# A change to a kernel

A Trainium2 kernel in raw Bass. Each change is traced through the code before it is run; then its result is given, and at the end why.

## The inputs

From the reference program:

~~~python
D_MODEL = 1024
BATCH = 1
SEQ = 256
DEPTH = 2
NORM_EPS = 1e-6
GLA_HEADS = 4
GLA_DV = D_MODEL // 8
GLA_DK = GLA_DV // 2
GLA_LOWRANK = 16
GLA_TAU = 16.0
GLA_CHUNK = 64
NSA_HEADS = 8
NSA_KV_GROUPS = 2
NSA_HEAD_DIM = D_MODEL // 16
CMP_BLOCK = 32
CMP_STRIDE = 16
CMP_HIDDEN = 4 * NSA_HEAD_DIM
SEL_BLOCK = 64
N_SELECT = 8
WINDOW = 512
Q_BLOCK = 128
D_INNER = 2 * D_MODEL
SSM_HEAD_DIM = 64
SSM_HEADS = D_INNER // SSM_HEAD_DIM
SSM_GROUPS = 4
SSM_STATE = 128
CONV_K = 4
SSM_CHUNK = 64
CONV_CH = D_INNER + 2 * SSM_GROUPS * SSM_STATE
FFN_DENSE = ((8 * D_MODEL // 3 + 127) // 128) * 128
N_EXPERTS = 8
TOP_K = 2
FFN_EXPERT = 7 * D_MODEL // 2
N_EVEN = (DEPTH + 1) // 2
N_ODD = DEPTH // 2
HYB_SPLITS = (GLA_HEADS * GLA_DK, GLA_HEADS * GLA_DK, GLA_HEADS * GLA_DV, GLA_LOWRANK, GLA_HEADS * GLA_DV,
              NSA_HEADS * NSA_HEAD_DIM, 6 * NSA_KV_GROUPS * NSA_HEAD_DIM, 3 * NSA_HEADS)
HYB_IN = sum(HYB_SPLITS)
SSM_SPLITS = (D_INNER, CONV_CH, SSM_HEADS)
def setup_inputs(seed=0):
    out = dict(first_inputs(seed))
    for name, value in second_inputs(seed + 1).items():
        if name != "x":
            out[name + "_2"] = value
    return out
def setup_inputs(seed=0):
    import zlib
    import numpy as np
    out = dict(_drawn_inputs(seed))
    spreads = {}
    factors = {'gla_gk_bias': 5.297,
     'nsa_cmp_pe': 4.675,
     'ssm_conv_b': 4.262,
     'ssm_d': 2.986,
     'pre_norm_gain_2': 2.835,
     'post_norm_gain_2': 3.711,
     'b_ada_2': 2.973}
    for name, (base, spread) in spreads.items():
        noise = np.random.default_rng([zlib.crc32(name.encode()), seed]).standard_normal(out[name].shape)
        drawn = base * np.exp(spread * noise) if base else spread * noise
        out[name] = __import__('jax').numpy.asarray(drawn.astype(out[name].dtype))
    for name, factor in factors.items():
        out[name] = (out[name] * factor).astype(out[name].dtype)
    return out
~~~

## The kernel

This version passes the check below. Parts that the changes do not touch are left out, as marked.

~~~python
import math
import numpy as np
import concourse.bass as bass
from concourse import mybir
from contextlib import ExitStack
F32 = mybir.dt.float32
F32R = mybir.dt.float32r
I32 = mybir.dt.int32
ALU = mybir.AluOpType
ACT = mybir.ActivationFunctionType
AX = mybir.AxisListType
D = 1024
T = 256
NT = 2
KD = 8
EPS = 1e-6
# ... lines 17 to 19 left out
HALF = 2048
# ... lines 21 to 37 left out
    at, out = 0, {}
# ... lines 39 to 46 left out
    at, out = 0, {}
# ... lines 48 to 53 left out
class Program:
# ... lines 55 to 76 left out
    def put(self, name, build, waits, signal=True):
        if signal:
            self.count[name] += 1
        self.queue[name].append((flat(waits), build, (self.sem[name], 1) if signal else None))
# ... lines 81 to 83 left out
    def dve(self, build, *waits):
        return self.put("vector", build, waits)
# ... lines 86 to 89 left out
    def dma(self, name, channel, out, in_, *waits):
        channel[1] += 16
        self.queue[name].append((flat(waits), lambda e: e.dma_start(out, in_), (channel[0], 16)))
# ... lines 93 to 95 left out
    def fence(self):
        marks = [(self.sem[n], self.count[n]) for n in self.NAMES[:4]]
        for n in self.NAMES[:4]:
            self.queue[n].append((flat(marks), None, None))
        return marks
# ... lines 101 to 133 left out
class Slots:
    def __init__(self, bufs):
        self.bufs, self.last, self.at = bufs, [[] for _ in bufs], 0
    def take(self):
        i = self.at % len(self.bufs)
        self.at += 1
        return i, self.bufs[i], self.last[i]
    def give(self, i, *tokens):
        self.last[i] = list(tokens)
class Ring:
    def __init__(self, P, slots, order):
        self.P, self.slots, self.order = P, slots, order
        self.asked, self.ready = [], {}
# ... lines 147 to 154 left out
        src, width = self.order[n]
        self.ready[n] = self.P.dma("sync", self.chan[i], self.slots[i][:, 0:width], src, after)
    def next(self, src, width=HALF):
        n = len(self.asked)
        self.asked.append((src, width))
        return n, self.slots[n % len(self.slots)], self.ready.get(n)
    def done(self, n, *tokens):
        self.load(n + len(self.slots), list(tokens))
class Split:
    def __init__(self, P, ring, high, low, order):
        self.P, self.ring, self.high, self.low, self.order = P, ring, high, low, order
        self.asked, self.ready, self.free = [], {}, [None] * len(high)
        self.made, self.raw, self.first = 0, None, []
    def make(self, src, width, part):
        P, i = self.P, self.made % len(self.high)
# ... lines 170 to 180 left out
        self.ready[self.made] = [a, b]
        self.made += 1
    def next(self, src, width, part):
        m = len(self.asked)
        self.asked.append((src, width, part))
        if self.order is None:
            self.make(src, width, part)
        elif m == 0:
            for k in range(len(self.high)):
                self.make(*self.order[k])
        i = m % len(self.high)
        return m, (self.high[i][:, 0:width // 2], self.low[i][:, 0:width // 2]), self.ready[m]
    def done(self, m, *tokens):
        self.free[m % len(self.high)] = list(tokens)
        if self.order is not None and m + len(self.high) < len(self.order):
            self.make(*self.order[m + len(self.high)])
class Reload:
    def __init__(self, P, slots):
        self.P, self.slots, self.n = P, slots, 0
        self.chan = [P.channel(f"s_r{i}") for i in range(len(slots))]
        self.free = [None for _ in slots]
    def next(self, src, width=HALF):
        i = self.n % len(self.slots)
        self.n += 1
        return i, self.slots[i], self.P.dma("sync", self.chan[i], self.slots[i][:, 0:width], src, self.free[i])
    def done(self, i, *tokens):
        self.free[i] = list(tokens)
# ... lines 208 to 215 left out
def build_model(nc, d, out, ctx):
    CL, CW = const_layout()
# ... lines 218 to 223 left out
    X = sb("X", [128, NT, D])
# ... lines 225 to 233 left out
    st = sb("st", [128, 64])
# ... lines 235 to 243 left out
    def schedule(pairs, order):
        P = Program(nc, ctx, sems)
        def C(name):
            a, w = CL[name]
            return cst[:, a:a + w]
        def V(name):
            a, w = PL[name]
            return par[:, a:a + w]
# ... lines 252 to 257 left out
            def get(self, *shape):
                n = int(np.prod(shape))
                assert self.at + n <= ARENA, (self.at, n)
                ap = arena[:, self.at:self.at + n]
                self.at += n
                if len(shape) == 2:
                    ap = ap.rearrange("p (a b) -> p a b", b=shape[1])
                elif len(shape) == 3:
                    ap = ap.rearrange("p (a b c) -> p a b c", b=shape[1], c=shape[2])
                return ap
        AR = Arena()
        head = P.dma("sync", P.channel("s_head"), par[:, :], d["par"])
        ring = Ring(P, ring_mem, order)
        split = Split(P, ring, split_hi, split_lo, pairs)
        first = P.channel("s_first")
        for dst, src in ((X[:, :, :], d["x"].rearrange("(t p) n -> p t n", p=128)), (cst[:, :], d["cst"]), (small[:, :], d["small"]),
                         (postok[:, :], d["pos"]), (d_dtw[:, :, :], d["dtw"])):
# ... lines 275 to 279 left out
        cmp2 = small[:, 0:256].rearrange("p (j h n) -> p j h n", j=2, h=2)
        gkup = small[0:16, 256:512]
        rows32 = small[:, 512:608].rearrange("p (a n) -> p a n", a=3)
        PB = Slots(banks)
# ... lines 284 to 292 left out
        def copy_on(which, out_, in_, *waits):
            if which == 0:
                return P.dve(lambda e: e.tensor_copy(out_, in_), *waits)
            return P.act(lambda e: e.activation(out_, in_, ACT.Copy), *waits)
        def tt(out_, a, b, op, *waits):
            return P.dve(lambda e: e.tensor_tensor(out_, a, b, op), *waits)
        def stt(out_, a, s, b, op0, op1, *waits):
            return P.dve(lambda e: e.scalar_tensor_tensor(out=out_, in0=a, scalar=s, in1=b, op0=op0, op1=op1), *waits)
        def ts(out_, a, s1, s2, op0, op1, *waits):
            if op1 is None:
                return P.dve(lambda e: e.tensor_scalar(out_, a, s1, None, op0), *waits)
            return P.dve(lambda e: e.tensor_scalar(out_, a, s1, s2, op0, op1), *waits)
        def recip(out_, a, *waits):
            return P.dve(lambda e: e.reciprocal(out_, a), *waits)
        def actf(out_, in_, f, *waits, bias=0.0, scale=1.0, accum=None):
            if accum is None:
                return P.act(lambda e: e.activation(out_, in_, f, bias=bias, scale=scale), *waits)
            return P.act(lambda e: e.activation(out_, in_, f, bias=bias, scale=scale, accum_out=accum), *waits)
        def mm(out_, a, b, start, stop, *waits, signal=False):
            return P.pe(lambda e: e.matmul(out_, a, b, start=start, stop=stop, skip_group_check=True),
                        *waits, signal=signal)
        def tr(out_, in_, n, *waits):
            return P.pe(lambda e: e.transpose(out_, in_, ident[0:n, 0:n]), *waits)
        def rsqrt(y, v, t0, *waits):
            a = actf(t0, v, ACT.Ln, *waits)
            a = actf(y, t0, ACT.Exp, a, scale=-0.5)
            b = tt(t0, y, v, ALU.mult, a)
            b = tt(t0, t0, y, ALU.mult, b)
            b = ts(t0, t0, -0.5, 1.5, ALU.mult, ALU.add, b)
            return tt(y, y, t0, ALU.mult, b)
# ... lines 323 to 373 left out
        def bg(n=2):
            for _ in range(n):
                if left:
                    left.pop(0)()
# ... lines 378 to 393 left out
        def row_bc(dst, cols, n, *waits):
            toks = []
            for c in range(0, n, 4):
                m = min(4, n - c)
                bi, bank, free = PB.take()
                for j in range(m):
                    tok = mm(bank[:, j * 128:(j + 1) * 128], cols[:, c + j:c + j + 1].broadcast_to([128, 128]), ident, True, True,
                             free, *waits, signal=(j == m - 1))
                toks.append(copy_on(1, dst[:, c * 128:(c + m) * 128], bank[:, 0:m * 128], tok))
                PB.give(bi, toks[-1])
            return toks
        def norm_mod(i):
# ... lines 406 to 408 left out
            toks = [actf(xn[:, t, :], X[:, t, :], ACT.Square, accum=ss[:, t:t + 1]) for t in range(NT)]
# ... lines 410 to 412 left out
            done = []
            for t in range(NT):
                x1 = ts(xn[:, t, :], X[:, t, :], y[:, t:t + 1], None, ALU.mult, None, b)
                for h in range(2):
# ... lines 417 to 421 left out
                    ends = []
                    for j in range(4):
                        k = 4 * h + j
                        o_, i_ = full[:, j, :], bank[:, j * 128:(j + 1) * 128]
# ... lines 426 to 432 left out
                    c1 = actf(hi, full, ACT.Copy, ends)
                    c2 = tt(lo, full, hi, ALU.subtract, c1)
# ... lines 435 to 441 left out
        def mm3(out_, a, b, start, stop, *waits, signal=False):
            mm(out_, a[0], b[0], start, False, *waits)
            mm(out_, a[0], b[1], False, False)
            return mm(out_, a[1], b[0], False, stop, signal=signal)
        def item(src, n, outs, *waits):
            for quarter in range(4):
                half, part = quarter // 2, quarter % 2
                if part == 0:
                    bg(1)
                m, w, ready = split.next(src[:, half * 4 * n:(half + 1) * 4 * n], 4 * n, part)
                wv = [x_.rearrange("p (k n) -> p k n", k=2) for x_ in w]
                for o_, t, c, width, first in outs:
                    for kk in range(2):
                        k = 2 * quarter + kk
                        wp = [x_[:, kk, c:c + width] for x_ in wv]
                        if t is None:
                            hp = [x_[:, k, :] for x_ in (hH, hL)]
                            tok = mm3(o_, wp, hp, k == 0 and first, k == 7, ready, *waits, signal=(kk == 1))
                        else:
                            hp = [x_[:, k, t * 128:(t + 1) * 128] for x_ in (hH, hL)]
                            tok = mm3(o_, hp, wp, k == 0 and first, k == 7, ready, *waits, signal=(kk == 1))
                split.done(m, tok)
            return tok
        def silu_(dst, src, tmp, *waits):
            return actf(dst, src, ACT.Silu, *waits)
        def turn(src, dst, n, *waits, scale=None):
            ends = []
            for k in range(0, n, 2):
                bi, bank, free = PB.take()
                for j in range(2):
                    for t in range(NT):
                        p = tr(bank[:, j * 256 + t * 128:j * 256 + (t + 1) * 128],
                               src[:, t, (k + j) * 128:(k + j + 1) * 128], 128, free, *waits)
                i_ = bank[:, :].rearrange("p (a b) -> p a b", a=2)
                if isinstance(dst, tuple):
                    hi, lo = (v_[:, k:k + 2, :] for v_ in dst)
                    t1 = actf(hi, i_, ACT.Copy, p)
# ... lines 479 to 487 left out
        def out_proj(pieces, tiles, src, *waits):
            H = Hold(4)
            for k in range(tiles):
                it, part = k // 2, k % 2
                half = src[it // 2, :, HALF * (it % 2):HALF * (it % 2) + HALF]
                m, w, ready = split.next(half, HALF, part)
                for t in range(NT):
                    for c in range(2):
                        tok = mm3(H.bufs[2 * t + c][:, :], [v_[:, k % 8, t * 128:(t + 1) * 128] for v_ in pieces[k // 8]],
                                  [x_[:, c * 512:(c + 1) * 512] for x_ in w], k == 0, k == tiles - 1, ready,
                                  H.last[2 * t + c], *waits, signal=(t == 1 and c == 1))
# ... lines 499 to 510 left out
        def attend(branches, pairs, finish):
            pbuf = Slots([AR.get(2, 256) for _ in range(4)])
            tbuf = Slots([AR.get(512) for _ in range(3)])
            mbuf = Slots([AR.get(2) for _ in range(4)])
# ... lines 515 to 517 left out
            H = Hold(2)
            def scores(i):
                bg(1)
# ... lines 521 to 524 left out
                pi, p, pfree = pbuf.take()
                mi, mx, mfree = mbuf.take()
                for j in range(2):
                    h = pairs[g][j]
                    tok = mm(bank[:, j * 256:j * 256 + nk], qT(h)[:, t * 128:(t + 1) * 128], kT(h)[:, 0:nk], True, True,
                             free, signal=(j == 1))
                ends = []
                for j in range(2):
                    h = pairs[g][j]
                    ends.append(stt(p[:, j, 0:nk], table[:, t * 256:t * 256 + nk], slope(h), bank[:, j * 256:j * 256 + nk],
                                    ALU.mult, ALU.add, tok, pfree))
                PB.give(bi, *ends)
                r = P.dve(lambda e: e.tensor_reduce(mx, p[:, :, 0:nk], AX.X, ALU.max, negate=True), ends, mfree)
                sums = sbuf[2 * b + t]
                es = [actf(p[:, j, 0:nk], p[:, j, 0:nk], ACT.Exp, r, bias=mx[:, j:j + 1], accum=sums[:, pairs[g][j]:pairs[g][j] + 1])
                      for j in range(2)]
                mbuf.give(mi, *es)
                stt_[i] = (pi, p, es)
            def turns(i):
                b, t, g = work[i]
                pi, p, es = stt_[i]
# ... lines 546 to 548 left out
                for j in range(2):
                    for s in range(t + 1):
                        tok = tr(bank[:, n * 128:(n + 1) * 128], p[:, j, s * 128:(s + 1) * 128], 128, es, free)
                        n += 1
                pbuf.give(pi, tok)
                cp = copy_on(i % 2, pT[:, 0:n * 128], bank[:, 0:n * 128], tok, tfree)
                PB.give(bi, cp)
                stt_[i] = (ti, pT, cp, es)
            def values(i):
                b, t, g = work[i]
                ti, pT, cp, es = stt_.pop(i)
                v = branches[b][2]
                ob = H.bufs[t]
                n = 0
                for j in range(2):
                    for s in range(t + 1):
                        h = pairs[g][j]
                        tok = mm(ob[:, h * 64:(h + 1) * 64], pT[:, n * 128:(n + 1) * 128], v(h, s), s == 0, s == t,
                                 cp, H.last[t], signal=True)
                        n += 1
                tbuf.give(ti, tok)
                if g == 3:
                    H.last[t] = finish(b, t, ob, sbuf[2 * b + t], [tok] + es)
            pipeline(len(work), (scores, turns, values), 2)
            H.back()
        def hybrid():
            norm_mod(0)
            start_phase()
            qa = AR.get(2, T)
            ka = AR.get(2, T)
            va = AR.get(NT, 512)
            ra = AR.get(NT, 512)
            qb = AR.get(4, T)
            kc2 = AR.get(2, T)
            vc2 = AR.get(2, T)
            kslc = AR.get(T)
            kwin = AR.get(T)
            vs = AR.get(NT, 256)
            lrT = AR.get(T)
            gb = AR.get(NT, 24)
            mix = AR.get(NT, D)
            off = [0]
            def hyb_item(m, outs, *waits):
                at = off[0]
                off[0] += 8 * m
                return item(d["hyb_w_in"][:, at:at + 8 * m], m, outs, *waits)
            def feat4():
                got = [PB.take() for _ in range(4)]
                p = hyb_item(512, [(g_[1][:, 0:256], None, 128 * j, 128, True) for j, g_ in enumerate(got)], [g_[2] for g_ in got])
                return got, p
            got, p = feat4()
            for j, (bi, bank, _) in enumerate(got):
                PB.give(bi, copy_on(j % 2, (qa if j < 2 else ka)[:, j % 2, :], bank[:, 0:256], p))
            for dst in (va, ra):
                got = [PB.take() for _ in range(NT)]
                p = hyb_item(512, [(g_[1][:, :], t, 0, 512, True) for t, g_ in enumerate(got)], [g_[2] for g_ in got])
                for t, (bi, bank, _) in enumerate(got):
                    PB.give(bi, copy_on(t, dst[:, t, :], bank[:, :], p))
            got, p = feat4()
            for j, (bi, bank, _) in enumerate(got):
                PB.give(bi, ts(qb[:, j, :], bank[:, 0:256], 0.125, None, ALU.mult, None, p))
            got, p = feat4()
            for j, (bi, bank, _) in enumerate(got):
                if j < 2:
                    dst = kc2 if j == 0 else vc2
                    ends = []
                    for g in range(2):
                        ends.append(copy_on(j, dst[0:64, g, :], bank[64 * g:64 * g + 64, 0:256], p))
                        ends.append(copy_on(j, dst[64:128, g, 0:255], bank[64 * g:64 * g + 64, 1:256], p))
                    PB.give(bi, *ends)
                else:
                    PB.give(bi, copy_on(j % 2, (kslc if j == 2 else kwin)[:, :], bank[:, 0:256], p))
            lr = AR.get(NT, 16)
            got = [PB.take() for _ in range(NT)]
            p = hyb_item(296, [(g_[1][:, 0:296], t, 0, 296, True) for t, g_ in enumerate(got)], [g_[2] for g_ in got])
            for t, (bi, bank, _) in enumerate(got):
                e1 = copy_on(1, vs[:, t, :], bank[:, 0:256], p)
                e2 = copy_on(1, lr[:, t, :], bank[:, 256:272], p)
                a = actf(gb[:, t, :], bank[:, 272:296], ACT.Exp, p, scale=-1.0)
                PB.give(bi, e1, e2, a)
                a = ts(gb[:, t, :], gb[:, t, :], 1.0, None, ALU.add, None, a)
                recip(gb[:, t, :], gb[:, t, :], a)
                bi, bank, free = PB.take()
                q = tr(bank[0:16, 0:128], lr[:, t, :], 128, e2, free)
# ... lines 633 to 833 stand in the diff
            br = []
            for kt, vo in ((kslc, 0), (kwin, 128)):
                br.append((lambda h: qb[hp_(h), h % 4, :], lambda h, kt=kt: kt[hp_(h), :],
                           lambda h, s, vo=vo: vs[:, s, vo + 64 * (h // 4):vo + 64 * (h // 4) + 64],
                           C("dist"), lambda h: slopes[h]))
            tmpo = [AR.get(8, 64) for _ in range(2)]
            otok = [None, None]
            def finish(b, t, bank, sums, toks):
                r = recip(sums, sums, toks)
                r = tt(sums, sums, gb[:, t, 1 + b:24:3], ALU.mult, r)
                a = tt(tmpo[t], bank[:, :].rearrange("p (h n) -> p h n", h=8), sums.unsqueeze(2).broadcast_to([128, 8, 64]),
                       ALU.mult, r, otok[t])
                otok[t] = tt(ob[t], ob[t], tmpo[t], ALU.add, a, ob_tok[t])
                ob_tok[t] = otok[t]
                return [a]
            attend(br, ((0, 1), (2, 3), (4, 5), (6, 7)), finish)
            P.fence()
            e = turn(mix, rT, 8)
            AR.at = 0
            H, tok = out_proj((rT,), 8, d["hyb_w_out"], e)
            P.fence()
            add_gated(0, H, tok, AR.get(4, 512))
        def ffn(gu, down_, tiles, after_h, load=None, hx=None):
            us = units(tiles)
            H = Hold(4)
            if load is None:
                aslots = Slots([[v_[:, i * 1024:(i + 1) * 1024].rearrange("p (k n) -> p k n", k=4) for v_ in (rH, rL)]
                                for i in range(2)])
            else:
                aslots = Slots([AR.get(4, T) for i in range(2)])
            sslots = Slots([AR.get(2, T) for i in range(2)])
            state = {}
            def evac(bi, bank, p, ab, j, afree):
                si, sl, sfree = sslots.take()
                a = actf(sl[:, 0, :], bank[:, 0:256], ACT.Silu, p, sfree)
                if load is not None:
                    m = [tt(ab[:, j, :], sl[:, 0, :], bank[:, 256:512], ALU.mult, a, afree)]
                    PB.give(bi, *m)
                else:
                    m = tt(sl[:, 1, :], sl[:, 0, :], bank[:, 256:512], ALU.mult, a)
                    PB.give(bi, m)
                    c1 = actf(ab[0][:, j, :], sl[:, 1, :], ACT.Copy, m, afree)
                    m = [c1, tt(ab[1][:, j, :], sl[:, 1, :], ab[0][:, j, :], ALU.subtract, c1, afree)]
                sslots.give(si, *m)
                return m
            def up(u):
                f, nt = us[u]
                ai, ab, afree = aslots.take()
                ends = []
                for it in range(nt // 2):
                    src = gu[f // 2 + it, :, :]
                    got = [PB.take() for _ in range(2)]
                    outs = [(g_[1][:, 256 * r:256 * r + 256], None, 256 * r + 128 * q, 128, r == 0)
                            for q, g_ in enumerate(got) for r in range(2)]
                    free = [g_[2] for g_ in got]
                    if load is None:
                        p = item(src, 512, outs, free, after_h)
                    else:
                        for half in range(2):
                            n, w, ready = load.next(src[:, half * HALF:(half + 1) * HALF])
                            wv = w.rearrange("p (k n) -> p k n", k=4)
                            for o_, _, c, width, first in outs:
                                for kk in range(4):
                                    k = 4 * half + kk
                                    p = mm(o_, wv[:, kk, c:c + width], hx[:, k, :], k == 0 and first, k == 7, ready, free,
                                           signal=(kk == 3))
                            load.done(n, p)
                    for q, (bi, bank, _) in enumerate(got):
                        ends += evac(bi, bank, p, ab, 2 * it + q, afree)
                state[u] = (ai, ab, ends)
            def down(u):
                f, nt = us[u]
                ai, ab, ends = state.pop(u)
                for kk in range(nt):
                    it, part = kk // 2, kk % 2
                    src = down_[u * 128:(u + 1) * 128, it * HALF:(it + 1) * HALF]
                    if load is None:
                        if part == 0:
                            bg(1)
                        n, w, ready = split.next(src, HALF, part)
                    elif part == 0:
                        n, raw, ready = load.next(src)
                    if load is not None:
                        w = [raw[:, part * QUARTER:(part + 1) * QUARTER]]
                    for t in range(NT):
                        for c in range(2):
                            o_, cs_, ts_ = H.bufs[2 * t + c][:, :], slice(c * 512, (c + 1) * 512), slice(t * 128, (t + 1) * 128)
                            first, last_ = f + kk == 0, f + kk == tiles - 1
                            sig = t == 1 and c == 1
                            if load is None:
                                tok = mm3(o_, [v_[:, kk, ts_] for v_ in ab], [x_[:, cs_] for x_ in w], first, last_,
                                          ready, ends, H.last[2 * t + c], signal=sig)
                            else:
                                tok = mm(o_, ab[:, kk, ts_], w[0][:, cs_], first, last_, ready, ends,
                                         H.last[2 * t + c], signal=sig)
                    if load is None:
                        split.done(n, tok)
                    elif part == 1:
                        load.done(n, tok)
                aslots.give(ai, tok)
# ... lines 934 to 945 left out
        def moe():
            start_phase()
            xn_at = AR.at
# ... lines 949 to 962 left out
            prev = []
            gates = []
            for t in range(NT):
# ... lines 966 to 986 left out
                prev = [x2]
# ... lines 988 to 1017 left out
            def gather(e_):
# ... lines 1019 to 1024 left out
                ends = []
                for q in range(2):
# ... lines 1027 to 1033 left out
                    es = [actf(full[:, j, :], bank[:, j * CAP:(j + 1) * CAP], ACT.Identity, p, ffree,
                               bias=mods[:, 3, 4 * q + j:4 * q + j + 1], scale=mods[:, 3, 8 + 4 * q + j:9 + 4 * q + j])
                          for j in range(4)]
                    PB.give(bi, *es)
                    c1 = actf(hg[0][:, 4 * q:4 * q + 4, :], full, ACT.Copy, es, hfree)
                    c2 = tt(hg[1][:, 4 * q:4 * q + 4, :], full, hg[0][:, 4 * q:4 * q + 4, :], ALU.subtract, c1, hfree)
# ... lines 1040 to 1050 left out
            H = Hold(2)
            NI = EXPERT_TILES // 2
            def up(q):
# ... lines 1054 to 1056 left out
                for quarter in range(4):
                    half, part = quarter // 2, quarter % 2
                    m, w, ready = split.next(d["moe_gu"][q, :, half * HALF:(half + 1) * HALF], HALF, part)
                    wv = [x_.rearrange("p (k n) -> p k n", k=2) for x_ in w]
                    for kk in range(2):
                        k = 2 * quarter + kk
                        p = mm3(bank[:, :], [v_[:, k, :] for v_ in hg], [x_[:, kk, :] for x_ in wv], k == 0, k == 7,
                                ready, free, hend, signal=(kk == 1))
# ... lines 1065 to 1500 left out
        def dump(i, src=None):
# ... lines 1502 to 1533 left out
def constants():
    CL, CW = const_layout()
    c = np.zeros((128, CW), np.float32)
    def put(name, a):
        at, w = CL[name]
# ... lines 1539 to 1610 left out
    q, k, v, lr, r, qb, kv, gb = np.split(w, [256, 512, 1024, 1040, 1552, 2064, 2832], axis=1)
    qb = qb.reshape(D, 2, 4, 64).transpose(0, 2, 1, 3).reshape(D, 512)
# ... lines 1613 to 1644 left out
~~~

## The check

Each version is built for the chip and then run in the instruction-level simulator with its race detector on. The run must end, and the outputs must be finite and agree with the reference within bounds. A version can fail by a data race, a semaphore race, a deadlock, NaN or inf, wrong values, a read of memory that it has not written, or a refusal by the build. The simulator fills memory that was never written with NaN and refuses most reads of bytes that still belong to an earlier tile.

## Change 1, to the kernel above

~~~diff
--- before.py
+++ after.py
@@ -633,201 +633,237 @@
                 PB.give(bi, copy_on(0, lrT[0:16, t * 128:(t + 1) * 128], bank[0:16, 0:128], q))
             P.fence()
             mark = AR.at
-            la = AR.get(2, T)
-            z = AR.get(2, T)
-            eb = AR.get(2, T)
-            ke = AR.get(2, T)
-            kem = AR.get(NT, 256)
-            attb = Slots([AR.get(128) for _ in range(4)])
-            S = AR.get(2, 128)
-            og = mix[:, :, 0:512]
-            gn = AR.get(128)
-            ldn = row_bc(gn, V("glan"), 1)
-            ends = []
-            dec = []
-            for j in range(2):
+            def gla():
+                la = AR.get(2, T)
+                z = AR.get(2, T)
+                eb = AR.get(2, T)
+                ke = AR.get(2, T)
+                kem = AR.get(NT, 256)
+                att = AR.get(4, 256)
+                og = mix[:, :, 0:512]
+                gn = AR.get(128)
+                ldn = row_bc(gn, V("glan"), 1)
+                zf, lf = (v_.rearrange("p j n -> p (j n)") for v_ in (z, la))
                 bi, bank, free = PB.take()
-                p = mm(bank[:, 0:256], gkup[:, j * 128:(j + 1) * 128], lrT[0:16, :], True, True, free, signal=True)
-                zz, ll = z[:, j, :], la[:, j, :]
-                t1 = ts(zz, bank[:, 0:256], V("gkb")[:, j:j + 1], None, ALU.add, None, p)
-                PB.give(bi, t1)
-                t2 = ts(ll, zz, -1.0, None, ALU.mult, None, t1)
-                t2 = tt(ll, zz, ll, ALU.max, t2)
-                t2 = actf(ll, ll, ACT.Exp, t2, scale=-1.0)
-                t2 = actf(ll, ll, ACT.Ln, t2, bias=1.0)
-                t2 = stt(ll, zz, 0.0, ll, ALU.min, ALU.subtract, t2)
-                t2 = ts(ll, ll, 1.0 / 16.0, None, ALU.mult, None, t2)
-                t2 = P.dve(lambda e, zz=zz, ll=ll: e.tensor_tensor_scan(zz, C("scanm"), ll, 0.0, ALU.mult, ALU.add), t2)
-                e1 = actf(eb[:, j, :], zz, ACT.Exp, t2)
+                for j in range(2):
+                    p = mm(bank[:, j * 256:(j + 1) * 256], gkup[:, j * 128:(j + 1) * 128], lrT[0:16, :], True, True, free, signal=True)
+                t1 = [ts(z[:, j, :], bank[:, j * 256:(j + 1) * 256], V("gkb")[:, j:j + 1], None, ALU.add, None, p) for j in range(2)]
+                PB.give(bi, *t1)
+                yield
+                t2 = ts(lf, zf, -1.0, None, ALU.mult, None, t1)
+                t2 = tt(lf, zf, lf, ALU.max, t2)
+                t2 = actf(lf, lf, ACT.Exp, t2, scale=-1.0)
+                t2 = actf(lf, lf, ACT.Ln, t2, bias=1.0)
+                yield
+                t2 = stt(lf, zf, 0.0, lf, ALU.min, ALU.subtract, t2)
+                t2 = ts(lf, lf, 1.0 / 16.0, None, ALU.mult, None, t2)
+                t2 = [P.dve(lambda e, j=j: e.tensor_tensor_scan(z[:, j, :], C("scanm"), la[:, j, :], 0.0, ALU.mult, ALU.add), t2)
+                      for j in range(2)]
+                yield
                 e2 = []
                 for n_ in range(4):
                     s = slice(64 * n_, 64 * n_ + 64)
-                    e2.append(actf(ke[:, j, s], zz[:, s], ACT.Exp, t2, bias=zz[:, 64 * n_ + 63:64 * n_ + 64], scale=-1.0))
-                t3 = tt(ke[:, j, :], ke[:, j, :], ka[:, j, :], ALU.mult, e2)
-                t5 = stt(qa[:, j, :], qa[:, j, :], 0.125, eb[:, j, :], ALU.mult, ALU.mult, e1)
-                e3 = actf(ll, zz, ACT.Exp, t2, scale=-1.0)
-                t4 = tt(ka[:, j, :], ka[:, j, :], ll, ALU.mult, e3, t3)
-                dec += [t3, t4, t5]
-            for t in range(NT):
-                bi, bank, free = PB.take()
-                for j in range(2):
-                    p = tr(bank[:, j * 128:(j + 1) * 128], ke[:, j, t * 128:(t + 1) * 128], 128, dec, free)
-                tok = copy_on(t, kem[:, t, :], bank[:, 0:256], p)
-                PB.give(bi, tok)
-                ends.append(tok)
-            Sc = [S] + [AR.get(2, 128) for _ in range(2)]
-            st_tok = None
-            for n_ in range(3):
-                bi, bank, free = PB.take()
-                t, half = n_ // 2, n_ % 2
-                r = slice(64 * half, 64 * half + 64)
-                for h in range(4):
-                    p = mm(bank[64 * (h % 2):64 * (h % 2) + 64, (h // 2) * 128:(h // 2) * 128 + 128],
-                           kem[r, t, h * 64:(h + 1) * 64], va[r, t, h * 128:(h + 1) * 128], True, True, ends, free, signal=(h == 3))
-                bsrc = bank[:, 0:256].rearrange("p (a b) -> p a b", a=2)
-                if n_ == 0:
-                    st_tok = copy_on(0, Sc[0][:, :, :], bsrc, p)
-                else:
-                    toks = []
+                    e2.append([actf(ke[:, j, s], z[:, j, s], ACT.Exp, t2, bias=z[:, j, 64 * n_ + 63:64 * n_ + 64], scale=-1.0)
+                               for j in range(2)])
+                e1 = actf(eb, z, ACT.Exp, t2)
+                e3 = actf(lf, zf, ACT.Exp, t2, scale=-1.0)
+                yield
+                t3 = tt(ke, ke, ka, ALU.mult, e2)
+                t5 = stt(qa, qa, 0.125, eb, ALU.mult, ALU.mult, e1)
+                t4 = tt(ka, ka, la, ALU.mult, e3, t3)
+                yield
+                ends = []
+                for t in range(NT):
+                    bi, bank, free = PB.take()
                     for j in range(2):
+                        p = tr(bank[:, j * 128:(j + 1) * 128], ke[:, j, t * 128:(t + 1) * 128], 128, t3, free)
+                    tok = copy_on(1, kem[:, t, :], bank[:, 0:256], p)
+                    PB.give(bi, tok)
+                    ends.append(tok)
+                yield
+                at_tok = {}
+                for t in range(NT):
+                    for odd in range(2):
+                        hp = slice(64 * odd, 64 * odd + 64)
+                        bi, bank, free = PB.take()
+                        for q in range(2):
+                            p = mm(bank[:, q * 128:(q + 1) * 128], ka[hp, q, t * 128:(t + 1) * 128], qa[hp, q, t * 128:(t + 1) * 128],
+                                   True, True, t4, t5, free, signal=(q == 1))
+                        ab = att[:, 2 * t + odd, :]
+                        a = ts(ab, bank[:, 0:256], 3e38, -3e38, ALU.min, ALU.max, p)
+                        PB.give(bi, a)
+                        ab = ab.rearrange("p (q n) -> p q n", q=2)
+                        at_tok[t, odd] = tt(ab, ab, C("glam").unsqueeze(1).broadcast_to([128, 2, 128]), ALU.mult, a)
+                    yield
+                Sc = [AR.get(2, 128) for _ in range(3)]
+                got = []
+                for n_ in range(3):
+                    bi, bank, free = PB.take()
+                    t, half = n_ // 2, n_ % 2
+                    r = slice(64 * half, 64 * half + 64)
+                    for h in range(4):
+                        p = mm(bank[64 * (h % 2):64 * (h % 2) + 64, (h // 2) * 128:(h // 2) * 128 + 128],
+                               kem[r, t, h * 64:(h + 1) * 64], va[r, t, h * 128:(h + 1) * 128], True, True, ends, free, signal=(h == 3))
+                    got.append((bi, bank, p))
+                st_tok = []
+                for n_, (bi, bank, p) in enumerate(got):
+                    bsrc = bank[:, 0:256].rearrange("p (a b) -> p a b", a=2)
+                    if n_ == 0:
+                        toks = [copy_on(0, Sc[0][:, :, :], bsrc, p)]
+                    else:
                         c = 64 * n_ + 63
-                        toks.append(stt(Sc[n_][:, j, :], Sc[n_ - 1][:, j, :], eb[:, j, c:c + 1], bsrc[:, j, :],
-                                        ALU.mult, ALU.add, p, st_tok))
-                    st_tok = toks
-                PB.give(bi, st_tok)
-            last = []
-            for t in range(NT):
-                bi, bank, free = PB.take()
-                for h in range(4):
-                    hp = slice(64 * (h % 2), 64 * (h % 2) + 64)
-                    b2, bk2, free2 = PB.take()
-                    p = mm(bk2[:, 0:128], ka[hp, h // 2, t * 128:(t + 1) * 128], qa[hp, h // 2, t * 128:(t + 1) * 128],
-                           True, True, dec, free2, signal=True)
-                    ai, ab, afree = attb.take()
-                    a = ts(ab, bk2[:, 0:128], 3e38, -3e38, ALU.min, ALU.max, p, afree)
-                    PB.give(b2, a)
-                    a = tt(ab, ab, C("glam"), ALU.mult, a)
-                    o_ = bank[:, h * 128:(h + 1) * 128]
-                    p = mm(o_, ab, va[:, t, h * 128:(h + 1) * 128], True, False, a, free, signal=True)
-                    attb.give(ai, p)
-                    for half in range(2):
-                        n_ = 2 * t + half
-                        if n_ == 0:
-                            continue
-                        p = mm(bank[64 * half:64 * half + 64, h * 128:(h + 1) * 128],
-                               qa[hp, h // 2, n_ * 64:n_ * 64 + 64], Sc[n_ - 1][hp, h // 2, :], False, half == 1,
-                               st_tok, signal=True)
-                c1 = copy_on(t, og[:, t, :], bank[:, :], p)
-                PB.give(bi, c1)
-                last.append(c1)
-            v8, y8, t8 = st[:, 32:40], st[:, 40:48], st[:, 48:56]
-            sq = AR.get(128)
-            prev = None
-            for t in range(NT):
-                for h in range(4):
-                    prev = actf(sq, og[:, t, h * 128:(h + 1) * 128], ACT.Square, last, prev, accum=v8[:, 4 * t + h:4 * t + h + 1])
-            b = ts(v8, v8, 1.0 / 128, EPS, ALU.mult, ALU.add, prev)
-            b = rsqrt(y8, v8, t8, b)
-            for t in range(NT):
-                m = mix[:, t, 0:512]
-                rr = silu_(ra[:, t, :], ra[:, t, :], None)
-                c = None
-                for h in range(4):
-                    c = stt(og[:, t, h * 128:(h + 1) * 128], og[:, t, h * 128:(h + 1) * 128], y8[:, 4 * t + h:4 * t + h + 1], gn,
-                            ALU.mult, ALU.mult, b, ldn)
-                tt(m, og[:, t, :], ra[:, t, :], ALU.mult, rr, c)
-            P.fence()
-            AR.at = mark
-            hid = AR.get(2, 2, 30)
-            htm = AR.get(2, 2, 30)
-            biasc = AR.get(2, 2)
-            kcT = AR.get(15)
-            vcm = AR.get(2, 64)
-            pe_ = V("pe").rearrange("p (j m) -> p j m", j=2)
-            hid_tok = []
-            for j in range(2):
-                src = kc2 if j == 0 else vc2
-                two = [ring.next(d["cmp_w1"][j, :, HALF * q:HALF * q + HALF]) for q in range(2)]
-                ready = [x_[2] for x_ in two]
-                wv = [x_[1][:, :].rearrange("p (m n) -> p m n", m=8) for x_ in two]
-                bi, bank, free = PB.take()
-                for hh in range(2):
-                    for m in range(16):
-                        rhs = src[:, :, 2 * m:2 * m + 16 * 14 + 1:16]
-                        mm(bank[:, hh * 32:hh * 32 + 30], wv[m // 8][:, m % 8, hh * 128:(hh + 1) * 128], rhs, m == 0, m == 15, ready, free)
-                    for m in range(16):
-                        p = mm(bank[:, 64 + hh:65 + hh], wv[m // 8][:, m % 8, hh * 128:(hh + 1) * 128], pe_[:, j, m:m + 1], m == 0, m == 15,
-                               ready, signal=(m == 15))
-                for x_ in two:
-                    ring.done(x_[0], p)
-                bt = copy_on(0, biasc[:, j, :], bank[:, 64:66], p)
-                for hh in range(2):
-                    a, q = hid[:, j, hh, :], htm[:, j, hh, :]
-                    t1 = ts(a, bank[:, hh * 32:hh * 32 + 30], biasc[:, j, hh:hh + 1], None, ALU.add, None, bt)
-                    t2 = tt(q, a, a, ALU.mult, t1)
-                    t2 = ts(q, q, 0.044715, 1.0, ALU.mult, ALU.add, t2)
-                    t2 = tt(q, q, a, ALU.mult, t2)
-                    t2 = actf(q, q, ACT.Exp, t2, scale=-2.0 * math.sqrt(2.0 / math.pi))
-                    t2 = ts(q, q, 1.0, None, ALU.add, None, t2)
-                    t2 = recip(q, q, t2)
-                    t2 = tt(a, a, q, ALU.mult, t2)
-                    hid_tok.append(t2)
-                PB.give(bi, t1)
-            bi, bank, free = PB.take()
-            for g in range(2):
-                for hh in range(2):
-                    p = mm(bank[64 * g:64 * g + 64, 0:15], cmp2[:, 0, hh, :], hid[:, 0, hh, 15 * g:15 * g + 15], hh == 0, hh == 1,
-                           hid_tok, free, signal=True)
-            c1 = copy_on(0, kcT, bank[:, 0:15], p)
-            PB.give(bi, c1)
-            bi, bank, free = PB.take()
-            for g in range(2):
-                for hh in range(2):
-                    p = mm(bank[0:15, 64 * g:64 * g + 64], hid[:, 1, hh, 15 * g:15 * g + 15], cmp2[:, 1, hh, :], hh == 0, hh == 1,
-                           hid_tok, free, signal=True)
-            c2 = copy_on(0, vcm[0:15, :, :], bank[0:15, 0:128].rearrange("p (a b) -> p a b", a=2), p)
-            PB.give(bi, c2)
+                        toks = [stt(Sc[n_][:, j, :], Sc[n_ - 1][:, j, :], eb[:, j, c:c + 1], bsrc[:, j, :],
+                                    ALU.mult, ALU.add, p, toks) for j in range(2)]
+                    st_tok.append(toks)
+                    PB.give(bi, *toks)
+                yield
+                last = []
+                for t in range(NT):
+                    for odd in range(2):
+                        hp = slice(64 * odd, 64 * odd + 64)
+                        bi, bank, free = PB.take()
+                        for q in range(2):
+                            h = 2 * q + odd
+                            p = mm(bank[:, q * 128:(q + 1) * 128], att[:, 2 * t + odd, q * 128:(q + 1) * 128],
+                                   va[:, t, h * 128:(h + 1) * 128], True, False, at_tok[t, odd], free, signal=True)
+                            for half in range(2):
+                                n_ = 2 * t + half
+                                if n_ == 0:
+                                    continue
+                                p = mm(bank[64 * half:64 * half + 64, q * 128:(q + 1) * 128],
+                                       qa[hp, q, n_ * 64:n_ * 64 + 64], Sc[n_ - 1][hp, q, :], False, half == 1,
+                                       st_tok[n_ - 1], signal=True)
+                        c1 = copy_on(odd, og[:, t, :].rearrange("p (q o n) -> p q o n", q=2, o=2)[:, :, odd, :],
+                                     bank[:, 0:256].rearrange("p (q n) -> p q n", q=2), p)
+                        PB.give(bi, c1)
+                        last.append(c1)
+                    yield
+                v8, y8, t8 = st[:, 32:40], st[:, 40:48], st[:, 48:56]
+                sq = [AR.get(128) for _ in range(2)]
+                prev = []
+                for t in range(NT):
+                    for h in range(4):
+                        prev.append(actf(sq[h % 2], og[:, t, h * 128:(h + 1) * 128], ACT.Square, last, prev[-2:-1],
+                                         accum=v8[:, 4 * t + h:4 * t + h + 1]))
+                b = ts(v8, v8, 1.0 / 128, EPS, ALU.mult, ALU.add, prev)
+                b = rsqrt(y8, v8, t8, b)
+                rr = silu_(ra, ra, None)
+                yield
+                for t in range(NT):
+                    c = [stt(og[:, t, h * 128:(h + 1) * 128], og[:, t, h * 128:(h + 1) * 128], y8[:, 4 * t + h:4 * t + h + 1], gn,
+                             ALU.mult, ALU.mult, b, ldn) for h in range(4)]
+                    tt(mix[:, t, 0:512], og[:, t, :], ra[:, t, :], ALU.mult, rr, c)
             ob = [mix[:, t, 512:1024].rearrange("p (h n) -> p h n", h=8) for t in range(NT)]
             ob_tok = [None, None]
-            fac = AR.get(8)
-            pc = AR.get(8, 15)
-            pcT = AR.get(8, 128)
-            prev = None
-            for t in range(NT):
-                cb_ = C("cmpb")[:, t * 120:(t + 1) * 120].rearrange("p (h n) -> p h n", h=8)
-                cm_ = C("cmpm")[:, t * 120:(t + 1) * 120].rearrange("p (h n) -> p h n", h=8)
+            def windows(src, g, q):
+                rows = src[:, g, 16 * q:16 * q + 240]
+                return rows.rearrange("p (n m two) -> p m n two", m=8, two=2)[:, :, :, 0]
+            def compressed():
+                win = AR.get(16, 30)
+                hid = AR.get(4, 30)
+                htm = AR.get(4, 30)
+                kcT = AR.get(15)
+                vcm = AR.get(2, 64)
+                fac = AR.get(NT, 8)
+                pc = AR.get(NT, 8, 15)
+                pcT = [v_.rearrange("p g (a n) -> p (g a) n", n=128) for v_ in (kc2, vc2)] + [AR.get(4, 128) for _ in range(2)]
+                pe_ = V("pe").rearrange("p (j m) -> p j m", j=2)
+                wf = None
+                b0, bank, free = PB.take()
+                for j in range(2):
+                    src = kc2 if j == 0 else vc2
+                    wt = [tt(win[:, 8 * q:8 * q + 8, 15 * g:15 * g + 15], windows(src, g, q),
+                             pe_[:, j, 8 * q:8 * q + 8].unsqueeze(2).broadcast_to([128, 8, 15]), ALU.add, wf)
+                          for g in range(2) for q in range(2)]
+                    two = [ring.next(d["cmp_w1"][j, :, HALF * q:HALF * q + HALF]) for q in range(2)]
+                    ready = [x_[2] for x_ in two]
+                    wv = [x_[1][:, :].rearrange("p (m n) -> p m n", m=8) for x_ in two]
+                    for hh in range(2):
+                        c = (2 * j + hh) * 32
+                        for m in range(16):
+                            p = mm(bank[:, c:c + 30], wv[m // 8][:, m % 8, hh * 128:(hh + 1) * 128], win[:, m, :], m == 0, m == 15,
+                                   ready, wt, free, signal=(m == 15))
+                    wf = p
+                    for x_ in two:
+                        ring.done(x_[0], p)
+                    yield
+                t1 = copy_on(0, hid, bank[:, 0:128].rearrange("p (a n) -> p a n", a=4)[:, :, 0:30], p)
+                PB.give(b0, t1)
+                t2 = tt(htm, hid, hid, ALU.mult, t1)
+                t2 = ts(htm, htm, 0.044715, 1.0, ALU.mult, ALU.add, t2)
+                t2 = tt(htm, htm, hid, ALU.mult, t2)
+                t2 = actf(htm, htm, ACT.Exp, t2, scale=-2.0 * math.sqrt(2.0 / math.pi))
+                yield
+                t2 = ts(htm, htm, 1.0, None, ALU.add, None, t2)
+                t2 = recip(htm, htm, t2)
+                hid_tok = tt(hid, hid, htm, ALU.mult, t2)
+                bi, bank, free = PB.take()
+                for g in range(2):
+                    for hh in range(2):
+                        p = mm(bank[64 * g:64 * g + 64, 0:15], cmp2[:, 0, hh, :], hid[:, hh, 15 * g:15 * g + 15], hh == 0, hh == 1,
+                               hid_tok, free, signal=True)
+                c1 = copy_on(0, kcT, bank[:, 0:15], p)
+                PB.give(bi, c1)
+                bi, bank, free = PB.take()
+                for g in range(2):
+                    for hh in range(2):
+                        p = mm(bank[0:15, 64 * g:64 * g + 64], hid[:, 2 + hh, 15 * g:15 * g + 15], cmp2[:, 1, hh, :], hh == 0, hh == 1,
+                               hid_tok, free, signal=True)
+                c2 = copy_on(0, vcm[0:15, :, :], bank[0:15, 0:128].rearrange("p (a b) -> p a b", a=2), p)
+                PB.give(bi, c2)
+                yield
+                cb_, cm_ = (C(n_).rearrange("p (t h n) -> p t h n", t=2, h=8) for n_ in ("cmpb", "cmpm"))
                 a = []
                 for g in range(2):
                     hp = slice(64 * g, 64 * g + 64)
                     bi, bank, free = PB.take()
-                    for h in range(4):
-                        p = mm(bank[:, h * 16:h * 16 + 15], qb[hp, h, t * 128:(t + 1) * 128], kcT[hp, :], True, True, c1, free,
-                               signal=(h == 3))
-                    bv = bank[:, 0:64].rearrange("p (h n) -> p h n", h=4)[:, :, 0:15]
-                    a.append(tt(pc[:, 4 * g:4 * g + 4, :], bv, cb_[:, 4 * g:4 * g + 4, :], ALU.add, p, prev))
-                    PB.give(bi, a[-1])
-                r = P.dve(lambda e: e.tensor_reduce(fac, pc, AX.X, ALU.max), a, prev)
-                a = tt(pc, pc, fac.unsqueeze(2).broadcast_to([128, 8, 15]), ALU.subtract, r)
-                a = actf(pc, pc, ACT.Exp, a)
-                a = tt(pc, pc, cm_, ALU.mult, a)
-                r = P.dve(lambda e: e.tensor_reduce(fac, pc, AX.X, ALU.add), a)
-                r = ts(fac, fac, 1e-20, None, ALU.max, None, r)
-                r = recip(fac, fac, r)
-                r = tt(fac, fac, gb[:, t, 0:24:3], ALU.mult, r)
+                    for t in range(NT):
+                        for h in range(4):
+                            c = 64 * t + 16 * h
+                            p = mm(bank[:, c:c + 15], qb[hp, h, t * 128:(t + 1) * 128], kcT[hp, :], True, True, c1, free,
+                                   signal=(t == 1 and h == 3))
+                    bv = bank[:, 0:128].rearrange("p (t h n) -> p t h n", t=2, h=4)
+                    ends = [tt(pc[:, t, 4 * g:4 * g + 4, :], bv[:, t, :, 0:15], cb_[:, t, 4 * g:4 * g + 4, :], ALU.add, p)
+                            for t in range(NT)]
+                    a += ends
+                    PB.give(bi, *ends)
+                pv, mv = (v_.rearrange("p t h n -> p (t h) n") for v_ in (pc, cm_))
+                fv = fac.rearrange("p t h -> p (t h)")
+                r = P.dve(lambda e: e.tensor_reduce(fv, pv, AX.X, ALU.max), a)
+                a = tt(pv, pv, fv.unsqueeze(2).broadcast_to([128, 16, 15]), ALU.subtract, r)
+                a = actf(pv, pv, ACT.Exp, a)
+                yield
+                a = tt(pv, pv, mv, ALU.mult, a)
+                r = P.dve(lambda e: e.tensor_reduce(fv, pv, AX.X, ALU.add), a)
+                r = ts(fv, fv, 1e-20, None, ALU.max, None, r)
+                r = recip(fv, fv, r)
+                r = tt(fac, fac, gb[:, :, 0:24:3], ALU.mult, r)
                 cps = []
-                for hh in range(2):
+                for i in range(4):
                     b2, bk2, free2 = PB.take()
                     for j in range(4):
-                        p = tr(bk2[0:15, j * 128:(j + 1) * 128], pc[:, 4 * hh + j, :], 128, a, free2)
-                    cp = copy_on(hh, pcT[0:15, 4 * hh:4 * hh + 4, :], bk2[0:15, :].rearrange("p (a b) -> p a b", a=4), p, prev)
+                        p = tr(bk2[0:15, j * 128:(j + 1) * 128], pv[:, 4 * i + j, :], 128, a, free2)
+                    cp = copy_on(i % 2, pcT[i][0:15, :, :], bk2[0:15, :].rearrange("p (a b) -> p a b", a=4), p)
                     PB.give(b2, cp)
                     cps.append(cp)
-                bi, bank, free = PB.take()
-                for h in range(8):
-                    p = mm(bank[:, h * 64:(h + 1) * 64], pcT[0:15, h, :], vcm[0:15, h // 4, :], True, True, cps, c2, free, signal=True)
-                prev = tt(ob[t], bank[:, :].rearrange("p (h n) -> p h n", h=8), fac.unsqueeze(2).broadcast_to([128, 8, 64]), ALU.mult, p, r)
-                PB.give(bi, prev)
-                ob_tok[t] = prev
+                yield
+                for t in range(NT):
+                    bi, bank, free = PB.take()
+                    for h in range(8):
+                        p = mm(bank[:, h * 64:(h + 1) * 64], pcT[2 * t + h // 4][0:15, h % 4, :], vcm[0:15, h // 4, :], True, True, cps, c2, free,
+                               signal=True)
+                    ob_tok[t] = tt(ob[t], bank[:, :].rearrange("p (h n) -> p h n", h=8), fac[:, t, :].unsqueeze(2).broadcast_to([128, 8, 64]),
+                                   ALU.mult, p, r)
+                    PB.give(bi, ob_tok[t])
+                    yield
+            tracks = [gla(), compressed()]
+            while tracks:
+                for track in list(tracks):
+                    bg(1)
+                    if next(track, track) is track:
+                        tracks.remove(track)
+            P.fence()
+            AR.at = mark
             slopes = [2.0 ** (-(h + 1)) for h in range(8)]
             def hp_(h):
                 return slice(64 * (h // 4), 64 * (h // 4) + 64)
~~~

### Trace

1. The diff is one hunk.
- The GLA part becomes the generator `gla()`. It merges both j into one bank, replaces `attb` by `att` (4×256), splits the output per `odd` and uses two `sq` buffers.
- `windows()` is new: a strided view of `kc2`/`vc2`.
- `compressed()` becomes a generator. It adds `win`, adds `pe_` before the matmul, holds bank `b0` over two yields, batches `pc`/`fac` over t, and builds `pcT` partly on `kc2`/`vc2`.
- The fence and `AR.at = mark` between the two parts go. The tracks interleave with `bg(1)`, then one fence and reset follow.

2. Arena. Before the mark, `hybrid` takes 9040 floats. `gla` takes 4·512+512+1024+128+768+256 = 4736. `compressed` takes 480+120+120+15+128+16+240+1024 = 2143. Both are live, so the peak is 15919 floats, against about 12600 for the old GLA part. `ARENA` is left out, so the assert cannot be tested. After `kcT` (15 floats) offsets are odd, which stays 4-byte aligned for fp32.

3. Bank rotation. `Slots.take` returns `self.bufs[self.at % len]` with `self.last[i]`, and has no notion of a slot in use. A bank that is taken and not yet given back is handed out again after `len(banks)` takes. Call the first take index 0 and follow the rounds, g for `gla`, c for `compressed`:
- g1: `row_bc` takes 0, the gk matmuls take 1.
- c1: `b0` is take 2, j=0.
- g2: none. c2: j=1, no take.
- g3: the `stt`, the scale and the scans, none. c3: `PB.give(b0, t1)` runs before any take.

No take from either track falls inside the hold of `b0`. Whether `bg(1)` takes banks, and whether `left` still has work here, is in lines left out. On the printed lines the hold is clean. In `gla`, three banks are held in `got` and given back before the next yield. Every other take is given back within its step.

4. Written-bits in the `b0` bank. Columns are c = 0, 32, 64, 96, width 30. Each group runs m = 0..15 to its end before the next start. The Trainium skill, PSUM — Partial Sum Buffer, states that a starting matmul clears the bits of the bank but not its data, so the finished groups keep their sums. The copy reads `[:, :, 0:30]` of each 32-block, exactly the written columns.

5. `windows`. For q=1 the rows are 16:256, and the element index is 16+16n+2m, at most 16+224+14 = 254. The unwritten column 255 of partitions 64:128 is never addressed. The old rhs for m' = 8q+m began at 2m' = 16q+2m with step 16, which is the same element. The view has shape [128, 8, 15], matching `win[:, 8q:8q+8, 15g:15g+15]`. Column order is g then n, as in the old two-dimensional rhs. Adding `pe_[:, j, m]` before the matmul gives W·src + W·pe, the old bias by linearity.

6. `win` reuse. The j=1 writes wait on `wf`, the matmul with hh=1, m=15 of j=0. The Trainium skill, TensorE: Matmul & The Clock Gate, states that matmuls start and end in program order, so that token covers every read of `win`. The matmuls wait on `wt`, all four writes.

7. `pcT[0]`, `pcT[1]` overwrite `kc2`, `vc2` on partitions 0:15. Can a write pass the `wt` reads? The chain is `cp` ← transpose ← `a` ← Exp ← `r` ← `ends` ← score matmul ← `c1` ← matmul ← `hid_tok` ← `t1` ← last j=1 matmul, which waited on the j=1 `wt` and follows the j=0 matmuls. Each link is a wait. The rearrange `p g (a n) -> p (g a) n` turns 2×256 into 4×128. Index i = 2t + h//4 holds `pv[:, 4i+j]` = (t, head 4·(i%2)+j), and the reader uses `pcT[2 * t + h // 4][0:15, h % 4, :]`. They agree.

8. GLA gate chain. `t1` is two writes of `z`, and the negation, max, Exp, Ln, `stt` and scale each wait on the previous. The scans write `z[:, j]` and wait on the scale, which followed the `stt` that read `zf`. `e3` overwrites `lf` and waits on the scan list that read `la`. `t4` writes `ka` after `t3` read it, through `e3, t3`. `e2` is a list of lists passed to `flat`, whose body is left out; the bank `free` lists already nest to that depth in `item`, where a list of lists is passed inside the waits.

9. Attention tiles. Each (t, odd) gets its own bank and one row range `hp`; q selects j, so head h = 2q+odd as before. `att[:, 2t+odd]` is written once, by the clamp `a`, then masked after `a`. The broadcast of `glam` has step 0 on a free dim of an input.

10. State. `Sc[n_]` reads `eb`. The wait is `p, toks`, with no `e1`. The matmul `p` sits on PE after the attention matmuls that waited on `t5`, and `t5` waited on `e1`, so the write of `eb` is ordered. In the comprehension `toks` still names the previous list until the assignment completes, so both j wait on `Sc[n_-1]`.

11. Output group, bank per (t, odd). For t=0, q=0: start over 128 partitions at columns 0:128, n_=0 skipped, n_=1 adds `Sc[0]` on partitions 64:128. Then q=1 starts at columns 128:256 after q=0 is finished. For t=1, n_=2 and 3 use `Sc[1]`, `Sc[2]` with `st_tok[1]`, `st_tok[2]`. Row tiles: the 128-row matmul and a 64-row one at `hp` share a bank, with one `hp` per bank. The old code mixed both halves in a bank, so the new code has fewer row tiles per bank, and none from different 64-row tiles. The copy view `p (q o n)` places head 2q+odd at columns (2q+odd)·128.

12. Norm. `sq[h % 2]` waits on `prev[-2:-1]`: empty for entries 0 and 1, entry 0 for entry 2, and so on, the previous writer of the same buffer. `rr` rewrites `ra` in place after the opening fence. The final `tt` waits on all four `c` and on `rr`. The scaling waits on `b`, which follows all Squares that read `og`.

13. Softmax in `compressed`. The `fv` max is read by the subtract; the sum overwrite waits on the masked `a`, downstream of it. The `fac` product reads `gb[:, :, 0:24:3]`, shape [128, 2, 8]. `ob_tok[t]` waits on `p, r`. Score banks are read at `[:, t, :, 0:15]`, the written columns.

14. Removed fence. The tracks share only `mix`, in disjoint column halves, and the banks, ordered by `free`. `st[:, 32:56]` is used by `gla` alone here. Every token is recorded before the instruction that waits on it, so no cycle forms in queue order. The closing fence precedes the arena reset.

15. No fault follows from the printed lines. The open points are the unseen `ARENA` limit and unseen `bg` bank use during the `b0` hold. The riskiest new access is the overwrite of `kc2`/`vc2` by `pcT`, closed by the chain through `t1 = copy_on(0, hid, ..., p)`. The version is expected to pass.

Verdict before the run: it passes the check (chance of passing: 66 in 100).

### Result

The version passed the check.

## Why change 1 passed

A near version failed with a data race:

~~~text
PsumBankConflict: PSUM bank conflict (core 0): PE WRITE(ps3) and the earlier PE WRITE(ps3) both use PSUM bank 3, partitions 64-95, and nothing orders them: the earlier instruction is PE instruction #663 and engine PE is only synchronized with PE instructions through #653. PSUM collision: two Tensor Engine matmuls from different row tiles (stationary operands at SBUF partitions 0 and 64, tiling mode 64x64) write the same PSUM bank quadrant (partitions 64-127 and 64-127) without ordering. The PE array runs different row tiles of one tiling mode concurrently; on trn2 this is NRT error 1004 (PSUM_COLLISION) at 4 or more fp32 columns per matmul and silently wrong sums at 1-2 columns.
[cut]
~~~

From that version to this one:

~~~diff
--- before.py
+++ after.py
@@ -720,19 +720,22 @@
                 last = []
                 for t in range(NT):
-                    bi, bank, free = PB.take()
-                    for h in range(4):
-                        hp = slice(64 * (h % 2), 64 * (h % 2) + 64)
-                        p = mm(bank[:, h * 128:(h + 1) * 128], att[:, 2 * t + h % 2, (h // 2) * 128:(h // 2 + 1) * 128],
-                               va[:, t, h * 128:(h + 1) * 128], True, False, at_tok[t, h % 2], free, signal=True)
-                        for half in range(2):
-                            n_ = 2 * t + half
-                            if n_ == 0:
-                                continue
-                            p = mm(bank[64 * half:64 * half + 64, h * 128:(h + 1) * 128],
-                                   qa[hp, h // 2, n_ * 64:n_ * 64 + 64], Sc[n_ - 1][hp, h // 2, :], False, half == 1,
-                                   st_tok[n_ - 1], signal=True)
-                    c1 = copy_on(0, og[:, t, :], bank[:, :], p)
-                    PB.give(bi, c1)
-                    last.append(c1)
+                    for odd in range(2):
+                        hp = slice(64 * odd, 64 * odd + 64)
+                        bi, bank, free = PB.take()
+                        for q in range(2):
+                            h = 2 * q + odd
+                            p = mm(bank[:, q * 128:(q + 1) * 128], att[:, 2 * t + odd, q * 128:(q + 1) * 128],
+                                   va[:, t, h * 128:(h + 1) * 128], True, False, at_tok[t, odd], free, signal=True)
+                            for half in range(2):
+                                n_ = 2 * t + half
+                                if n_ == 0:
+                                    continue
+                                p = mm(bank[64 * half:64 * half + 64, q * 128:(q + 1) * 128],
+                                       qa[hp, q, n_ * 64:n_ * 64 + 64], Sc[n_ - 1][hp, q, :], False, half == 1,
+                                       st_tok[n_ - 1], signal=True)
+                        c1 = copy_on(odd, og[:, t, :].rearrange("p (q o n) -> p q o n", q=2, o=2)[:, :, odd, :],
+                                     bank[:, 0:256].rearrange("p (q n) -> p q n", q=2), p)
+                        PB.give(bi, c1)
+                        last.append(c1)
                     yield
                 v8, y8, t8 = st[:, 32:40], st[:, 40:48], st[:, 48:56]
~~~

The weak place is the GLA output loop, where `qa[hp, q, n_ * 64:n_ * 64 + 64]` is a 64-row stationary operand at partition 0 or 64. The Trainium skill, PSUM — Partial Sum Buffer, states that two TensorE writes from different row tiles of one tiling mode into one bank and quadrant collide. The message agrees.

The near version took one bank per t and alternated `hp` with `h % 2`. It likely failed at t=0, where only n_=1 runs: h=0 and h=1 both write partitions 64:128, from rows 0 and 64, as the message names. Their waits, `at_tok`, `free` and `st_tok`, carry no token of the preceding matmul.

This version moves `PB.take()` inside `for odd in range(2):`, so each bank sees one `hp`. A later reuse waits on `free`, which is `c1`, itself waiting on `p`.

The old passing loop also mixed both halves in one bank. There each head's first output matmul waited on the VectorE mask `a`, which waited on that head's `bk2` matmul, issued after the previous head's writes. Batching `att` ahead removed that round trip. The change was not run on the chip.

The trace in hindsight. The forecast was right. Step 11 decided it: "with one `hp` per bank". It missed what ordered the old mixed bank, and step 15 ranked `pcT` as riskiest instead. Step 2 miscounts: the printed `AR.get` calls of `hybrid` before the mark sum to 8528 floats, not 9040, so the peak it derives is 15407, not 15919. Steps 2, 3 and 8 rested on left-out lines: `ARENA`, the bank use of `bg`, and the nesting that `flat` accepts. The pass settles all three: the arena assert held and the nested `e2` built, and the hold of `b0` raised nothing in the simulator.

To carry over. When a change batches the producers ahead of a matmul loop, check whether 64-row matmuls with stationary operands at partitions 0 and 64 write the same PSUM bank and quadrant, and whether a removed cross-engine wait was what ordered them.
